# Odd-mixer layer norm moved to GpSimd, bias table built by one 33-row matmul, small loads gated on x, schedule constants retuned

A Trainium2 kernel in Tile, reviewed for correctness before it was run.

## The reference

~~~python
import math
import jax, jax.numpy as jnp
from jax import lax
import numpy as np
D_MODEL = 1024
BATCH = 1
SEQ = 512
DEPTH = 2
HEAD_DIM = 64
SC_WIDTH = 512
SC_TAPS = 3
DA_HEADS = 8
DA_WIDTH = DA_HEADS * HEAD_DIM
DA_PAIRS = ((128, 1), (512, 4), (2048, 16))
CC_WIDTH = 512
CC_TAPS = 31
SB_HEADS = 8
SB_WIDTH = SB_HEADS * HEAD_DIM
BLOCK_Q = 128
D_FF = 2816
FFN_TAPS = 3
REL_BUCKETS = 32
REL_MAX_DIST = 2048
EPS = 1e-6
N_EVEN = (DEPTH + 1) // 2
N_ODD = DEPTH // 2
EVEN_IN = 3 * SC_WIDTH + 3 * DA_WIDTH
EVEN_MIX = SC_WIDTH + DA_WIDTH
ODD_IN = 2 * CC_WIDTH + 3 * SB_WIDTH
ODD_MIX = CC_WIDTH + SB_WIDTH
kernel_name = "hybrid_shortconv_dilated_conformer_stickbreak"
def rms_norm(x, g):
    xf = x.astype(jnp.float32)
    y = xf * lax.rsqrt(jnp.mean(xf * xf, axis=-1, keepdims=True) + EPS)
    return (y * g.astype(jnp.float32)).astype(x.dtype)
def layer_norm(x, g, b):
    xf = x.astype(jnp.float32)
    mu = jnp.mean(xf, axis=-1, keepdims=True)
    var = jnp.mean(jnp.square(xf - mu), axis=-1, keepdims=True)
    y = (xf - mu) * lax.rsqrt(var + EPS) * g.astype(jnp.float32) + b.astype(jnp.float32)
    return y.astype(x.dtype)
def causal_dwconv(x, w):
    taps, c = w.shape
    return lax.conv_general_dilated(
        x, w[:, None, :].astype(x.dtype), window_strides=(1,),
        padding=((taps - 1, 0),), dimension_numbers=("NWC", "WIO", "NWC"),
        feature_group_count=c)
def t5_bucket(dist):
    max_exact = REL_BUCKETS // 2
    d = jnp.maximum(dist, 1).astype(jnp.float32)
    large = max_exact + (jnp.log(d / max_exact) / math.log(REL_MAX_DIST / max_exact)
                         * (REL_BUCKETS - max_exact)).astype(jnp.int32)
    large = jnp.minimum(large, REL_BUCKETS - 1)
    return jnp.where(dist < max_exact, dist, large)
def dilated_branch(q, k, v, span, dilation, rel_bias):
    b, s, h, dh = q.shape
    L = s // dilation
    n = b * dilation
    def to_sub(t):
        return jnp.swapaxes(t.reshape(b, L, dilation, h, dh), 1, 2).reshape(n, L, h, dh)
    def from_sub(t):
        t = t.reshape((b, dilation, L) + t.shape[3:])
        return jnp.swapaxes(t, 1, 2).reshape((b, s) + t.shape[3:])
    qs, ks, vs = to_sub(q), to_sub(k), to_sub(v)
    bq = math.gcd(BLOCK_Q, L)
    nb = L // bq
    kp = jnp.pad(ks, ((0, 0), (span, 0), (0, 0), (0, 0)))
    vp = jnp.pad(vs, ((0, 0), (span, 0), (0, 0), (0, 0)))
    idx = jnp.arange(nb)[:, None] * bq + jnp.arange(bq + span)[None, :]
    kb = kp[:, idx]
    vb = vp[:, idx]
    qb = qs.reshape(n, nb, bq, h, dh)
    logits = jnp.einsum("nbqhd,nbkhd->nbhqk", qb, kb) / math.sqrt(dh)
    rel = jnp.arange(bq)[:, None] - jnp.arange(bq + span)[None, :] + span
    valid = ((rel >= 0) & (rel <= span))[None] & ((idx - span) >= 0)[:, None, :]
    bias = rel_bias.astype(jnp.float32)[t5_bucket(jnp.clip(rel, 0, span) * dilation)]
    logits = logits + jnp.transpose(bias, (2, 0, 1))[None, None]
    logits = jnp.where(valid[None, :, None], logits, -jnp.inf)
    m = jnp.max(logits, axis=-1)
    p = jnp.exp(logits - m[..., None])
    den = jnp.sum(p, axis=-1)
    u = jnp.einsum("nbhqk,nbkhd->nbqhd", p, vb)
    m = jnp.transpose(m, (0, 1, 3, 2))
    den = jnp.transpose(den, (0, 1, 3, 2))
    return from_sub(u), from_sub(m), from_sub(den)
def stick_breaking(q, k, v):
    b, s, h, dh = q.shape
    nb = s // BLOCK_Q
    qb = jnp.moveaxis(q.reshape(b, nb, BLOCK_Q, h, dh), 1, 0)
    kpos = jnp.arange(s)
    def one_block(args):
        qi, start = args
        z = jnp.einsum("bqhd,bkhd->bhqk", qi, k) / math.sqrt(dh)
        qpos = start + jnp.arange(BLOCK_Q)
        before = (kpos[None, :] < qpos[:, None])[None, None]
        log_beta = jax.nn.log_sigmoid(z)
        log_rest = jnp.where(before, log_beta - z, 0.0)
        later = lax.cumsum(log_rest, axis=3, reverse=True) - log_rest
        a = jnp.where(before, jnp.exp(log_beta + later), 0.0)
        return jnp.einsum("bhqk,bkhd->bqhd", a, v)
    o = lax.map(one_block, (qb, jnp.arange(nb) * BLOCK_Q))
    return jnp.moveaxis(o, 0, 1).reshape(b, s, h, dh)
def even_mixer(h, w_in, w_out, w_sc, rel_bias):
    b, s, _ = h.shape
    p = h @ w_in
    o1 = SC_WIDTH
    o3 = 3 * SC_WIDTH
    gate_b, gate_c, xa, q, k, v = jnp.split(
        p, [o1, 2 * o1, o3, o3 + DA_WIDTH, o3 + 2 * DA_WIDTH], axis=-1)
    y_a = gate_b * causal_dwconv(gate_c * xa, w_sc)
    heads = lambda t: t.reshape(b, s, DA_HEADS, HEAD_DIM).astype(jnp.float32)
    q, k, v = heads(q), heads(k), heads(v)
    outs = [dilated_branch(q, k, v, win // dil, dil, rel_bias) for win, dil in DA_PAIRS]
    u = jnp.stack([o[0] for o in outs])
    m = jnp.stack([o[1] for o in outs])
    den = jnp.stack([o[2] for o in outs])
    wgt = jnp.exp(m - jnp.max(m, axis=0, keepdims=True))
    o = jnp.einsum("gbsh,gbshd->bshd", wgt, u) / jnp.sum(wgt * den, axis=0)[..., None]
    y_b = o.reshape(b, s, DA_WIDTH).astype(h.dtype)
    return jnp.concatenate([y_a, y_b], axis=-1) @ w_out
def odd_mixer(h, w_in, w_out, w_cc, b_cc, ln_g, ln_b):
    b, s, _ = h.shape
    p = h @ w_in
    c2 = 2 * CC_WIDTH
    a, gate, q, k, v = jnp.split(
        p, [CC_WIDTH, c2, c2 + SB_WIDTH, c2 + 2 * SB_WIDTH], axis=-1)
    g = a * jax.nn.sigmoid(gate)
    g = causal_dwconv(g, w_cc) + b_cc.astype(g.dtype)
    y_c = jax.nn.silu(layer_norm(g, ln_g, ln_b))
    heads = lambda t: t.reshape(b, s, SB_HEADS, HEAD_DIM).astype(jnp.float32)
    y_d = stick_breaking(heads(q), heads(k), heads(v)).reshape(b, s, SB_WIDTH).astype(h.dtype)
    return jnp.concatenate([y_c.astype(h.dtype), y_d], axis=-1) @ w_out
def conv_ffn(h, w_up, w_conv, b_conv, w_down):
    g, u = jnp.split(h @ w_up, 2, axis=-1)
    g = causal_dwconv(g, w_conv) + b_conv.astype(g.dtype)
    return (jax.nn.silu(g) * u) @ w_down
def setup_inputs(seed: int = 0) -> dict:
    key = jax.random.key(seed)
    ks = jax.random.split(key, 20)
    nrm = lambda k, shape, scale: jax.random.normal(k, shape, jnp.float32) * scale
    return {
        "x": nrm(ks[0], (BATCH, SEQ, D_MODEL), 1.0),
        "norm_g": 1.0 + nrm(ks[1], (DEPTH, 4, D_MODEL), 0.05),
        "rel_bias": nrm(ks[2], (REL_BUCKETS, DA_HEADS), 0.5),
        "w_in_even": nrm(ks[3], (N_EVEN, D_MODEL, EVEN_IN), D_MODEL ** -0.5),
        "w_out_even": nrm(ks[4], (N_EVEN, EVEN_MIX, D_MODEL), EVEN_MIX ** -0.5),
        "w_sc": nrm(ks[5], (N_EVEN, SC_TAPS, SC_WIDTH), SC_TAPS ** -0.5),
        "w_in_odd": nrm(ks[6], (N_ODD, D_MODEL, ODD_IN), D_MODEL ** -0.5),
        "w_out_odd": nrm(ks[7], (N_ODD, ODD_MIX, D_MODEL), ODD_MIX ** -0.5),
        "w_cc": nrm(ks[8], (N_ODD, CC_TAPS, CC_WIDTH), CC_TAPS ** -0.5),
        "b_cc": nrm(ks[9], (N_ODD, CC_WIDTH), 0.02),
        "ln_cc_g": 1.0 + nrm(ks[10], (N_ODD, CC_WIDTH), 0.05),
        "ln_cc_b": nrm(ks[11], (N_ODD, CC_WIDTH), 0.02),
        "w_up": nrm(ks[12], (DEPTH, D_MODEL, 2 * D_FF), D_MODEL ** -0.5),
        "w_ffn_conv": nrm(ks[13], (DEPTH, FFN_TAPS, D_FF), FFN_TAPS ** -0.5),
        "b_ffn_conv": nrm(ks[14], (DEPTH, D_FF), 0.02),
        "w_down": nrm(ks[15], (DEPTH, D_FF, D_MODEL), D_FF ** -0.5),
    }
def reference(x, norm_g, rel_bias, w_in_even, w_out_even, w_sc, w_in_odd, w_out_odd,
              w_cc, b_cc, ln_cc_g, ln_cc_b, w_up, w_ffn_conv, b_ffn_conv, w_down):
    for layer in range(DEPTH):
        h = rms_norm(x, norm_g[layer, 0])
        if layer % 2 == 0:
            i = layer // 2
            mix = even_mixer(h, w_in_even[i], w_out_even[i], w_sc[i], rel_bias)
        else:
            i = layer // 2
            mix = odd_mixer(h, w_in_odd[i], w_out_odd[i], w_cc[i], b_cc[i], ln_cc_g[i], ln_cc_b[i])
        x = x + rms_norm(mix, norm_g[layer, 1])
        h = rms_norm(x, norm_g[layer, 2])
        x = x + rms_norm(conv_ffn(h, w_up[layer], w_ffn_conv[layer], b_ffn_conv[layer], w_down[layer]),
                         norm_g[layer, 3])
    return x
_drawn_inputs = setup_inputs
def setup_inputs(seed=0):
    import zlib
    import numpy as np
    out = dict(_drawn_inputs(seed))
    spreads = {}
    factors = {'b_cc': 3.66, 'ln_cc_b': 7.483, 'b_ffn_conv': 3.616}
    for name, (base, spread) in spreads.items():
        noise = np.random.default_rng([zlib.crc32(name.encode()), seed]).standard_normal(out[name].shape)
        drawn = base * np.exp(spread * noise) if base else spread * noise
        out[name] = __import__('jax').numpy.asarray(drawn.astype(out[name].dtype))
    for name, factor in factors.items():
        out[name] = (out[name] * factor).astype(out[name].dtype)
    return out
~~~

## The kernel before

This version passed the check below.

Parts that the change does not touch are left out, as marked.

~~~python
import bisect
import math
from contextlib import ExitStack, contextmanager
import numpy as np
import concourse.bass as bass
import concourse.tile as tile
from concourse import mybir
from concourse.masks import make_identity
from concourse._compat import with_exitstack
F32 = mybir.dt.float32
F32R = mybir.dt.float32r
BF16 = mybir.dt.bfloat16
AF = mybir.ActivationFunctionType
ALU = mybir.AluOpType
PSUM = bass.MemoryType.PSUM
DRAM = bass.MemoryType.DRAM
P = 128
S = 512
NT = S // P
D = 1024
KD = D // P
DFF = 2816
NF = DFF // P
ROUNDS = ((0, 3), (3, 3), (6, 3), (9, 2))
NH = 8
HD = 64
EPS = 1e-6
NEG = -1e30
TW = 640
NB_T4 = 29
NB_T2 = 7
NB_RBC = 2
NB_WR = 4
NB_WH = 6
NWARM = 10
NG = 2
LEAD = 15.46
AHEAD = 0.01
KEEP_PJ = 0
KEEP_PP = 0
KEEP_Z = 1
KEEP_L = 1
LAG_B = 1.942
LAG_C = 6.9
EV_T0 = 14.58
EV_DT = 1.38
EV_END = 22.54
OD_T0 = 6.016
OD_DT = 3.526
OD_END = 67.469
LN_T = 158.491
C_T0 = [0.49, -22.57, 38.09, -3.42]
C_DT = [0.87, 1.0, 0.92, 1.06]
FIN_V = (1, 5, 7)
FIN = (0, 256, 512)
FIN_K = 1
FIN_X = 19.76
LAG_X = 2.62
LAG_T = 0.0
LEAD_R = 20.0
LAG_S = 1.22
O_PRE = ("g1", "a1", "q0", "k0")
O_ORDER = ("c0", "q0", "q1", "c1", "c2", "c3", "v", "q2", "q3")
POOL_CONV = (1, 3)
LEAD_S = 13.711
SIDE_T0 = 9.416
SIDE_DT = 7.98
PRE_G = ((0, 1), (1,))
OWN = ((False, False), (False, True))
NB_CP = 2
DMA_LAT = 1.75
DMA_BW = 0.36e6
DMA_END = 1.7
VO_NG = 0
VO_SC = VO_NG + 64
VO_CC = VO_SC + 12
VO_BCC = VO_CC + 124
VO_LNG = VO_BCC + 4
VO_LNB = VO_LNG + 4
VO_FC = VO_LNB + 4
VO_FB = VO_FC + 132
VW = VO_FB + 44
def o_col(n):
    return {"a": 0, "g": 4, "q": 8, "k": 12}[n[0]] + int(n[1])
class View:
    def __init__(self, t, steps, p, a, dt):
        self.t, self.steps, self.p, self.a, self.dt = t, steps, p, a, dt
    @property
    def shape(self):
        return (len(self.p),) + self.a.shape
    def step(self, name, *a, **k):
        return self.steps + ((name, a, k),)
# ... lines 93 to 139 left out
class Planned:
    def __init__(self, shape, dt, make, slots, keep, whole, psum):
        self.shape, self.dt, self.make, self.slots, self.keep = shape, dt, make, slots, keep
        self.whole, self.psum, self.real = whole, psum, None
        self.users, self.left, self.taken, self.end = [], 0, False, 0.0
    def view(self):
        a = np.arange(math.prod(self.shape[1:])).reshape(self.shape[1:])
        return View(self, (), range(self.shape[0]), a, self.dt)
class Task:
    def __init__(self, eng, key, no):
        self.eng, self.key, self.no = eng, key, no
        self.calls, self.cost, self.preds, self.succs, self.tiles = [], 0.0, set(), [], []
        self.func, self.bytes, self.fin, self.turn, self.port = None, 0, None, None, False
class Engine:
    def __init__(self, plan, name):
# ... lines 155 to 157 left out
LAT = {("tensor", "tensor"): 0.0, ("scalar", "scalar"): 0.0, ("vector", "vector"): 0.127,
       ("gpsimd", "gpsimd"): 0.102, ("gpsimd", "scalar"): 0.075, ("gpsimd", "vector"): 0.075,
       ("scalar", "vector"): 0.131, ("vector", "scalar"): 0.13, ("vector", "gpsimd"): 0.16}
TABLES = {"Exp": 1, "Silu": 2, "Sigmoid": 3}
class Plan:
# ... lines 163 to 167 left out
    def tile(self, pool, shape, dt, name, tag=None, bufs=1, keep=0, whole=False, psum=False):
        tag = tag or name
        slots = self.pools.setdefault(tag, Slots(bufs))
        def make():
            return pool.tile(list(shape), dt, tag=tag, name=name, bufs=bufs)
# ... lines 173 to 240 left out
    def order(self):
# ... lines 242 to 252 left out
        while len(out) < len(self.tasks):
            best = None
            for e, ts in ready.items():
                cand = []
                for t in ts:
# ... lines 258 to 260 left out
                    new = [x for x in t.tiles if not x.taken]
                    ok = True
                    for x in new:
                        f = x.slots.free
                        if len(f) <= x.keep or sum(y.slots is x.slots for y in new) > len(f):
                            ok = False
                            break
                        s = max(s, min(f) + 0.1)
# ... lines 269 to 277 left out
            if best is None:
                for e, ts in ready.items():
                    for t in sorted(ts, key=lambda t: t.key)[:6]:
                        print(e, t.key, t.calls[0][0], [(x.make.__closure__[2].cell_contents if 0 else x.shape, len(x.slots.free), x.keep) for x in t.tiles if not x.taken])
                raise RuntimeError("no task can start")
            s, t = best
            ready[t.eng].remove(t)
            for x in t.tiles:
                if not x.taken:
                    x.taken = True
                    f = x.slots.free
                    f.remove(min(f))
# ... lines 290 to 294 left out
            if t.bytes:
                now[t.eng] = s + (1.0 if t.eng == "gpsimd" else 0.45)
                dma = max(dma, s + DMA_LAT) + t.bytes / DMA_BW
                t.fin = dma + DMA_END
# ... lines 299 to 321 left out
def out_columns(a, k):
    return (k["out"] if "out" in k else a[0]).a.size
def cost(eng, m, a, k, t):
    out = k["out"] if "out" in k else a[0]
    ins = [v for v in list(a[1:]) + [v for n, v in k.items() if n != "out"] if isinstance(v, View)]
    if m == "dma_start":
        v = out if isinstance(out, View) else ins[0]
        t.bytes = 4 * v.a.size * len(v.p)
        return 0.0
    n = out.a.size
    psum = any(v.t.psum for v in ins)
    if eng == "tensor":
        if ins[0].dt == BF16:
            return 0.0133 + n * 0.4167e-3
        return max(0.109, 0.0133 + n * 0.4167e-3)
    if eng == "scalar":
        if len(a) > 2 and a[2].name in TABLES:
            t.func = a[2].name
        few = sum(v.a.size == 1 for v in ins)
        return n * 0.834e-3 + (0.051 if psum else 0.093) + 0.093 * few
    if eng == "vector":
        few = sum(v.a.size == 1 for v in ins)
        if m in ("memset", "reciprocal") or n <= 4:
            return n * 1.042e-3 + 0.065
        if m == "tensor_scalar" and not psum and not out.t.psum:
            return n * 0.521e-3 + 0.127
        return n * 1.042e-3 + (0.069 if not few or m == "tensor_tensor_reduce" else 0.129)
    if m == "memset":
        return 0.06 + n * 0.8e-3
    if n <= 4:
        return 0.3 + 0.165 * n
    return 0.147 + n * 2.105e-3
@with_exitstack
def trunk_kernel(ctx, tc, xT, vecs, relb, onehot, lnc, maskb,
                 wf, w1e, wve, woe, w1o, wvo, woo, wup, wdn, outT):
    nc = Plan(tc.nc)
    cpool = ctx.enter_context(tc.tile_pool(name="cpool", bufs=1))
    wpool = ctx.enter_context(tc.tile_pool(name="wpool", bufs=1))
    big = ctx.enter_context(tc.tile_pool(name="big", bufs=1))
    tmp = ctx.enter_context(tc.tile_pool(name="tmp", bufs=1))
    sml = ctx.enter_context(tc.tile_pool(name="sml", bufs=1))
    psd = ctx.enter_context(tc.tile_pool(name="psd", bufs=1, space=PSUM))
    dram = ctx.enter_context(tc.tile_pool(name="dram", bufs=1, space=DRAM))
    cnt = [0]
    def nm(s):
        cnt[0] += 1
        return f"{s}{cnt[0]}"
    def C(shape, dt, name):
        return nc.tile(cpool, shape, dt, name)
    def T4(shape=(P, 2, S), dt=F32R, n="t4", keep=0):
        return nc.tile(big, shape, dt, nm(n), "t4", NB_T4, keep)
    def T2(n="t2", shape=(P, S), dt=F32, keep=0):
        return nc.tile(tmp, shape, dt, nm(n), "t2", NB_T2, keep)
    def PB(n="ps", keep=0):
        return nc.tile(psd, (P, S), F32, nm(n), "ps", 8, keep, psum=True)
    def SM(n, w=NT):
        return nc.tile(sml, (P, w), F32, nm(n), n, 4)
    def RBC():
        return nc.tile(tmp, (P, S), F32, nm("rbc"), "rbc", NB_RBC)
    def vc(i):
        return vec[:, i:i + 1]
    identb, mk_sb = C((P, P), BF16, "identb"), C((P, P), BF16, "mk_sb")
    HV = ((0, S // 2), (S // 2, S))
    HEADS = ((0, slice(0, HD), slice(HD, P)), (1, slice(HD, P), slice(0, HD)))
    warm = C((P, S), BF16, "warm")
    nc.gpsimd.memset(warm, 0.0)
    wps = PB("warm")
    with nc.together():
        for _ in range(NWARM):
            nc.tensor.matmul(wps, warm[:, 0:P], warm, start=True, stop=True)
    mhalf = C((P, NT), F32, "mhalf")
    nc.vector.memset(mhalf, -0.5)
    vec = C((P, VW), F32, "vec")
    with nc.at(-5.0):
        nc.sync.dma_start(vec[:, 0:VO_SC], vecs[:, 0:VO_SC])
    nc.scalar.copy(C((P, NT), F32, "tbl"), mhalf)
    x_t = []
    def xtiles():
        ts = [T4((P, 2, S), F32, "x") for _ in range(KD // 2)]
        x_t[:] = [ts[k // 2][:, k % 2] for k in range(KD)]
    xtiles()
    ident = C((P, P), F32, "ident")
# ... lines 404 to 406 left out
    def wsplit(raw, wh, wl, sl):
        t = nc.scalar.copy(wh[:, sl], raw[:, sl])
        nc.vector.tensor_tensor(wl[:, sl], raw[:, sl], wh[:, sl].bitcast(F32), op=ALU.subtract)
        return t
    def wpair(n):
        w = nc.tile(wpool, (P, 2, n), F32R, nm("wp"), "wp", NB_WH)
        return w[:, 0], w[:, 1]
    def walloc(n):
        raw = nc.tile(wpool, (P, n), F32, nm("wr"), "wr", NB_WR)
        return raw, *wpair(n)
    def wchunk(src, n):
        if isinstance(src, Ahead):
            with nc.at(nc.t - LEAD_S):
                wh, wl = wpair(n)
                with nc.after(nc.main_at(nc.t)):
                    nc.in_turn(nc.sync.dma_start(wh.bitcast(F32), src.h))
                    nc.in_turn(nc.sync.dma_start(wl.bitcast(F32), src.l))
            return wh, wl
        with nc.at(nc.t - LEAD):
            raw, wh, wl = walloc(n)
            nc.in_turn(nc.sync.dma_start(raw, src))
            nc.in_turn(wsplit(raw, wh, wl, slice(0, n)), "split")
        return wh, wl
    class Ahead:
        def __init__(self, src):
            self.src = src
            self.h, self.l = (nc.tile(dram, (P, KD * P), F32, nm(t), whole=True) for t in ("dh", "dl"))
        def split(self):
            raw, wh, wl = walloc(KD * P)
            with nc.after(nc.main_at(nc.t)):
                nc.sync.dma_start(raw, self.src)
            wsplit(raw, wh, wl, slice(0, KD * P))
            nc.sync.dma_start(self.h, wh.bitcast(F32))
# ... lines 440 to 453 left out
    def kview(w):
        return w.rearrange("p (k c) -> p k c", c=P)
    def wtile(src, nk):
        wh, wl = wchunk(src, nk * P)
        return kview(wh), kview(wl)
    def mm3(ps, ah, al, bh, bl, first, last, more=False):
        with nc.together():
            for a, b, start, stop in ((ah, bh, first, False), (ah, bl, False, False), (al, bh, False, last)):
                nc.tensor.matmul(ps, a, b, start=start, stop=stop, skip_group_check=more)
    def kstep(ps, w, k, r, first, last, c0=0, c1=S):
        mm3(ps[:, c0:c1], w[0][:, k], w[1][:, k], r[:, 0, c0:c1], r[:, 1, c0:c1], first, last)
    def mm_tile(ps, w, rhs, nk, c0=0, c1=S):
        for k in range(nk):
            kstep(ps, w, k, rhs[k], k == 0, k == nk - 1, c0, c1)
    def split(dst_h, dst_l, src):
        nc.scalar.copy(dst_h, src)
        nc.vector.tensor_tensor(dst_l, src, dst_h.bitcast(F32), op=ALU.subtract)
    def col_sum(accs, ones, t0=0, t1=NT):
        ps = PB("st")
        with nc.together():
            for t in range(t0, t1):
                for i, a in enumerate(accs):
                    nc.tensor.matmul(ps[:, t:t + 1], a[:, t * P:(t + 1) * P], ones,
                                     start=(i == 0), stop=(i == len(accs) - 1))
        return ps
    def rsq(col, ps, t0=0, t1=NT):
        c0 = SM("c0")
        nc.vector.tensor_scalar(c0[:, t0:t1], ps[:, t0:t1], EPS, None, ALU.add)
        nc.gpsimd.tensor_tensor(col[:, t0:t1], c0[:, t0:t1], mhalf[:, t0:t1], ALU.pow)
    def bcast(col, t0=0, t1=NT):
        ps = PB("bc")
        with nc.together():
            for t in range(t0, t1):
                nc.tensor.matmul(ps[:, t * P:(t + 1) * P], col[:, t:t + 1].broadcast_to([P, P]), ident,
                                 start=True, stop=True)
        return ps
    def ng(l, i, k):
        return vc(VO_NG + (l * 4 + i) * KD + k)
    class Norm:
        def __init__(self):
            self.us = [T4(n="u") for _ in range(KD)]
            self.col = SM("col")
            self.bc = RBC()
        def rstd(self, accs, t0=0, t1=NT):
            rsq(self.col, col_sum(accs, onesd, t0, t1), t0, t1)
            pb = bcast(self.col, t0, t1)
            nc.scalar.copy(self.bc[:, t0 * P:t1 * P], pb[:, t0 * P:t1 * P])
    def make_u(nr, l, i, k, c0, c1):
        g, u, x = ng(l, i, k), nr.us[k], x_t[k]
        nc.scalar.activation(u[:, 0, c0:c1], x[:, c0:c1], AF.Copy, scale=g)
        nc.vector.scalar_tensor_tensor(u[:, 1, c0:c1], x[:, c0:c1], g, u[:, 0, c0:c1].bitcast(F32),
                                       op0=ALU.mult, op1=ALU.subtract)
    def sqadd(acc, y, k, c0, c1):
        if k == 0:
            nc.scalar.activation(acc[:, c0:c1], y[:, c0:c1], AF.Square)
            return
        sq = T2("sq")
        nc.scalar.activation(sq[:, c0:c1], y[:, c0:c1], AF.Square)
        nc.vector.tensor_tensor(acc[:, c0:c1], acc[:, c0:c1], sq[:, c0:c1], op=ALU.add)
    def group(pss, ws, nr, c0, c1):
        for k in range(KD):
            for ps, w in zip(pss, ws):
                kstep(ps, w, k, nr.us[k], k == 0, k == KD - 1, c0, c1)
        return nc.tasks[-1]
    def first_group():
        nr = Norm()
        ws = []
        pss = [PB("sg") for _ in range(4)]
        acc, first = T2("acc"), None
        for k in range(KD):
            with nc.at(nc.t - 2.0, 0.0):
                nc.in_turn(nc.sync.dma_start(x_t[k], xT[k]))
                make_u(nr, 0, 0, k, 0, S)
                if k % 2 == 0:
                    ws.append(walloc(2 * S))
                raw, wh, wl = ws[-1]
                c = (k % 2) * S
                cuts = (0, S // 2, S) if k == 0 else (0, S)
                for c0, c1 in zip(cuts[:-1], cuts[1:]):
                    nc.t += 0.01
                    sl = slice(c + c0, c + c1)
                    nc.in_turn(nc.sync.dma_start(raw[:, sl], wf[k, :, c0:c1]))
                    wsplit(raw, wh, wl, sl)
            for m, ps in enumerate(pss):
                sl = slice(c + m * P, c + (m + 1) * P)
                mm3(ps, wh[:, sl], wl[:, sl], nr.us[k][:, 0], nr.us[k][:, 1], k == 0, k == KD - 1)
            first = first or nc.tasks[-1]
            sqadd(acc, x_t[k], k, 0, S)
        with nc.after(first):
            nc.gpsimd.dma_start(vec[:, VO_SC:VW], vecs[:, VO_SC:VW])
        nr.first = first
        nr.rstd([acc])
        return nr, pss
    def post_rstd(col, accs, c0, c1):
        t0, t1 = c0 // P, c1 // P
        rsq(col, col_sum(accs, onesd, t0, t1), t0, t1)
        return bcast(col, t0, t1)
    def half_x(l, i_post, ys, bc, c0, c1, nr, nxt, scaled):
        for k in range(KD):
            y, x = ys[k], x_t[k]
            if scaled:
                nc.vector.tensor_tensor(y[:, c0:c1], y[:, c0:c1], bc[:, c0:c1], op=ALU.mult)
            else:
                nc.vector.scalar_tensor_tensor(y[:, c0:c1], y[:, c0:c1], ng(l, i_post, k), bc[:, c0:c1],
                                               op0=ALU.mult, op1=ALU.mult)
            nc.vector.tensor_tensor(x[:, c0:c1], x[:, c0:c1], y[:, c0:c1], op=ALU.add)
            make_u(nr, nxt[0], nxt[1], k, c0, c1)
    def turn_x(l, i_post, ys, sums, c0, c1, nr, nxt):
        ts = range(c0 // P, c1 // P)
        col = SM("pcol")
        for t in ts:
            tsl, c = slice(t, t + 1), SM("c0")
            nc.vector.scalar_tensor_tensor(c[:, tsl], sums[0][:, tsl], EPS, sums[1][:, tsl],
                                           op0=ALU.add, op1=ALU.add)
            nc.gpsimd.tensor_tensor(col[:, tsl], c[:, tsl], mhalf[:, tsl], ALU.pow)
            nc.scalar.activation(ys[t][:, 0], ys[t][:, 0], AF.Copy, scale=col[:, tsl])
            nc.vector.tensor_scalar(ys[t][:, 1], ys[t][:, 1], col[:, tsl], None, ALU.mult)
        n = c1 - c0
        for k in range(0, KD, 2):
            ps = PB("ty")
            with nc.together():
                for i in range(2):
                    q, c = divmod((k + i) * P, S)
                    for t in ts:
                        o = i * n + t * P - c0
                        nc.tensor.transpose(out=ps[:, o:o + P], in_=ys[t][:, q, c:c + P], identity=ident)
            for i in range(2):
                x = x_t[k + i][:, c0:c1]
                nc.vector.scalar_tensor_tensor(x, ps[:, i * n:(i + 1) * n], ng(l, i_post, k + i), x,
                                               op0=ALU.mult, op1=ALU.add)
# ... lines 584 to 587 left out
    def transition(l, i_post, ys, half, nxt, srcs):
        nr, acc = Norm(), T2("acc")
        pss = [PB("sg") for _ in srcs]
        xds = [nc.tile(dram, (P, S), F32, nm("xd")) for _ in range(KD)]
        update(l, i_post, ys, half, nr, nxt)
        ws = [wtile(s, KD) for s in srcs]
        for c0, c1 in HV:
            nr.first = group(pss, ws, nr, c0, c1)
            with nc.at(nc.t + LAG_S, 0.0):
                for k in range(KD):
                    sqadd(acc, x_t[k], k, c0, c1)
                nr.rstd([acc], c0 // P, c1 // P)
            if i_post == 1:
                for k in range(KD):
                    nc.sync.dma_start(xds[k][:, c0:c1], x_t[k][:, c0:c1])
        if i_post == 1:
            x_t[:] = xds
        return nr, pss
    def update(l, i_post, ys, half, nr=None, nxt=None):
# ... lines 607 to 619 left out
    def ytiles():
        ts = [T4((P, 2, S), F32, "y") for _ in range(KD // 2)]
        return [ts[k // 2][:, k % 2] for k in range(KD)]
    def finish_tile(l, i_post, ys, m, ps, c0, c1, acc, add, scaled, own):
        y = ys[m][:, c0:c1]
        src = y
        if add:
            nc.vector.tensor_tensor(y, y, ps[:, c0:c1], op=ALU.add)
        elif scaled:
            src = ps[:, c0:c1]
        else:
            nc.scalar.copy(y, ps[:, c0:c1])
# ... lines 632 to 686 left out
    def down(l, q0, nq, acts, ys, first, sums):
        last, h = bool(sums), S
        with nc.at(nc.t - LEAD_R, 0.0):
            raws = []
            for q in range(q0, q0 + nq):
                rs = [nc.tile(wpool, (P, D), F32, nm("wr"), "wr", NB_WR) if q == q0 else T4((P, D), F32, "wq")
# ... lines 693 to 700 left out
        X, Q = ([PB(n) for _ in range(2)] for n in ("dx", "dq"))
        Z = [PB("dz") for _ in range(2)]
        L, R = slice(0, h), slice(h, D)
# ... lines 704 to 749 left out
    def ffn(l, nr, pre, ys, side):
        for r, (q0, nq) in enumerate(ROUNDS):
# ... lines 752 to 767 left out
            for _ in down(l, q0, nq, acts, ys, r == 0, None):
                side.step()
    def proj(src, us):
        ps = PB("pj", KEEP_PJ)
        mm_tile(ps, wtile(src, KD), us, KD)
        return ps
    def v_proj(src, us, col):
        pss = [PB("pv", KEEP_PJ) for _ in range(NT)]
        for q in range(4):
# ... lines 777 to 784 left out
        for t in range(NT):
            v = T4((P, NH, 2, HD), F32R, "v")
            pv = pss[t].rearrange("p (h d) -> p h d", d=HD)
            nc.scalar.activation(v[:, :, 0], pv, AF.Copy, scale=col[:, t:t + 1])
            nc.vector.scalar_tensor_tensor(v[:, :, 1], pv, col[:, t:t + 1], v[:, :, 0].bitcast(F32),
                                           op0=ALU.mult, op1=ALU.subtract)
            vs.append(v.rearrange("p h a d -> p h (a d)"))
        return vs
    def qk_evac(ps, bc, scale, stack):
        t = ps
        if bc is not None:
            t = T2("qk")
            if scale is None:
                nc.vector.tensor_tensor(t, ps, bc, op=ALU.mult)
# ... lines 799 to 801 left out
    def stack_q(t):
        o = T4(n="qs")
        for h, own, other in HEADS:
            nc.scalar.copy(o[own, h], t[own])
            nc.vector.tensor_tensor(o[other, h], t[own], o[own, h].bitcast(F32), op=ALU.subtract)
        return o
    def stack_k(t):
        o, lo = T4(n="ks"), T4(n="kl")
        for h, own, other in HEADS:
            nc.scalar.copy(o[own, h], t[own])
            nc.vector.tensor_tensor(lo[own, h], t[own], o[own, h].bitcast(F32), op=ALU.subtract)
            for w in (o, lo):
                nc.sync.dma_start(w[other, h].bitcast(F32), w[own, h].bitcast(F32))
        return o, lo
    def scores(ps, h, i, q, k, last=True):
        par, n = h % 2, (i + 1) * P
        isl = slice(i * P, n)
        with nc.together():
            nc.tensor.matmul(ps[:, 0:n], q[:, par, isl], k[0][:, par, 0:n], start=True, stop=False)
            nc.tensor.matmul(ps[:, 0:n], q[:, par, isl], k[1][:, par, 0:n], start=False, stop=last)
            if not last:
                nc.tensor.matmul(ps[:, isl], identb, mk_sb, start=False, stop=True)
    def pt_split(pts, ps, i):
        isl = slice(i * P, (i + 1) * P)
# ... lines 826 to 837 left out
    def attention(rows, vs, qks, mix, t0, dt):
        for h in range(NH):
            pr, par = divmod(h, 2)
            pts = T4(n="pt"), T4(n="pt"), T4((P, 2, 2, S // 2), n="pt")
            for i in range(NT):
                with nc.at(t0 + dt * (h * NT + i), 0.0):
                    L = rows(h, i, *qks[pr])
                    nc.t += LAG_B * dt
                    ps = PB("tp")
                    with nc.together():
                        for j in range(i + 1):
                            nc.tensor.transpose(out=ps[:, j * P:(j + 1) * P], in_=L[:, j * P:(j + 1) * P],
                                                identity=ident)
                    pt_split(pts, ps, i)
            with nc.at(t0 + dt * (h * NT + NT + LAG_C), 0.0):
                po = PB("po")
                for j in range(NT):
                    with nc.together():
                        for a in range(2):
                            nc.tensor.matmul(po[:, j * P:S], vs[j][:, h], pt_rhs(pts, j, a),
                                             start=(j == 0 and a == 0), stop=(j == NT - 1 and a == 1))
                if par == 0:
                    yt = T2("yt")
                lo = T2("pvlo")
                nc.scalar.copy(lo[0:HD], po[HD:P])
                nc.vector.tensor_tensor(yt[par * HD:(par + 1) * HD], po[0:HD], lo[0:HD], op=ALU.add)
                if par == 1:
                    y = T4(n="yb")
                    split(y[:, 0], y[:, 1], yt)
                    mix[4 + pr] = y
    def mixer_even(nr, pre):
        us, col, bc = nr.us, nr.col, nr.bc
        mix = [None] * KD
        t0 = nc.t
        rb_sb = C((32, NH), F32, "rb_sb")
        oh_sb, lc_sb = T4((32, TW), F32, "oh"), T4((1, TW), F32, "lc")
        one8 = C((1, NH), F32, "one8")
        with nc.after(nr.first):
            nc.gpsimd.dma_start(rb_sb, relb)
            nc.gpsimd.dma_start(oh_sb, onehot)
            nc.gpsimd.dma_start(lc_sb, lnc)
            nc.vector.memset(one8, 1.0)
        zr = nc.tile(dram, (NH, TW), F32, "zr", whole=True)
        fr = T4((NH, TW), F32, "fr")
        for c0, cn in ((0, 512), (512, TW - 512)):
            ps = PB("fb")
            with nc.together():
                nc.tensor.matmul(ps[0:NH, 0:cn], rb_sb, oh_sb[:, c0:c0 + cn], start=True, stop=False)
                nc.tensor.matmul(ps[0:NH, 0:cn], one8, lc_sb[:, c0:c0 + cn], start=False, stop=True)
            nc.scalar.copy(fr[:, c0:c0 + cn], ps[0:NH, 0:cn])
        nc.gpsimd.dma_start(zr, fr)
        zs = []
        for h in range(NH):
            with nc.at(t0 + EV_T0 + EV_DT * NT * (h - 3)):
                zb = nc.tile(dram, (P, TW), F32, f"zb{h}", whole=True)
                nc.gpsimd.dma_start(zb, zr[h:h + 1].broadcast_to([P, TW]))
                if h % 2 == 0:
                    zt = T4((P, 2, S), F32, "zt", 1)
                src = zb.rearrange("p w -> (p w)")[P - 1:P - 1 + P * (TW - 1)]
                src = src.rearrange("(p w) -> p w", w=TW - 1)[:, 0:S]
                nc.gpsimd.dma_start(zt[:, h % 2], src)
                zs.append(zt[:, h % 2])
        def qk(pr, q=None, k=None):
            q = q or proj(w1e[12 + pr], us)
            a = qk_evac(q, bc, 0.125, stack_q)
            return a, qk_evac(k or proj(w1e[16 + pr], us), bc, None, stack_k)
        def sc(j, gc=None, xa=None):
            a, t = T2("gc"), T2("xa")
            nc.vector.tensor_tensor(a, gc or proj(w1e[4 + j], us), bc, op=ALU.mult)
            nc.vector.tensor_tensor(t, xa or proj(w1e[8 + j], us), bc, op=ALU.mult)
            nc.gpsimd.tensor_tensor(t, t, a, op=ALU.mult)
            cw = [vc(VO_SC + j * 3 + q) for q in range(3)]
            c = T2("scc")
            nc.scalar.activation(c, t, AF.Copy, scale=cw[2])
            nc.vector.scalar_tensor_tensor(c[:, 1:S], t[:, 0:S - 1], cw[1], c[:, 1:S],
                                           op0=ALU.mult, op1=ALU.add)
            nc.vector.scalar_tensor_tensor(c[:, 2:S], t[:, 0:S - 2], cw[0], c[:, 2:S],
                                           op0=ALU.mult, op1=ALU.add)
            nc.gpsimd.tensor_tensor(c, c, bc, op=ALU.mult)
            ff = T2("scf")
            nc.vector.tensor_tensor(ff, proj(w1e[j], us), c, op=ALU.mult)
            y = T4(n="ya")
            split(y[:, 0], y[:, 1], ff)
            mix[j] = y
# ... lines 922 to 929 left out
        def rows(h, i, q, k):
# ... lines 931 to 936 left out
            L = T2("L", keep=KEEP_L)
# ... lines 938 to 949 left out
    def mixer_odd(nr, pre):
# ... lines 951 to 953 left out
        banks = dict(zip(O_PRE, pre))
        onesc, ones, mk_f = C((P, 1), F32, "onesc"), RBC(), T2("mkf", (P, P))
        with nc.after(nr.first):
            nc.vector.tensor_copy(identb, ident)
            nc.vector.memset(onesc, 1.0 / 512)
            nc.gpsimd.dma_start(mk_f, maskb)
            nc.vector.tensor_copy(mk_sb, mk_f)
            nc.gpsimd.memset(ones, 1.0)
        scol, ncol = SM("scol"), SM("ncol")
        nc.vector.tensor_scalar(scol, col, 0.125, None, ALU.mult)
        nc.vector.tensor_scalar(ncol, col, -0.125, None, ALU.mult)
        gps = [T4((P, 2, S), F32, "gp") for _ in range(2)]
        ats = [T4((P, 2, S), F32, "ca") for _ in range(2)]
        gp = [gps[j // 2][:, j % 2] for j in range(4)]
        accs = [ats[j // 2][:, j % 2] for j in range(4)]
        def get(n):
            return banks.pop(n) if n in banks else proj(w1o_s[n], us)
        def glu(j):
            sg, g, acc = T2("sg"), gp[j], accs[j]
            nc.vector.tensor_tensor(sg, get(f"g{j}"), bc, op=ALU.mult)
            nc.scalar.activation(sg, sg, AF.Sigmoid)
            nc.vector.tensor_tensor(g, get(f"a{j}"), bc, op=ALU.mult)
            nc.gpsimd.tensor_tensor(g, g, sg, op=ALU.mult)
            def cw(q):
                return vc(VO_CC + j * 31 + q)
            pool = j in POOL_CONV
            with nc.at(t0 + C_T0[j]):
# ... lines 981 to 985 left out
                for d in range(1, 31):
                    nc.t += C_DT[j]
                    if pool:
                        pr = nc.tile(tmp, (P, S), F32, nm("cp"), "cp", NB_CP)
                        nc.scalar.activation(pr[:, 0:S - d], g[:, 0:S - d], AF.Copy, scale=cw(30 - d))
                        nc.gpsimd.tensor_tensor(acc[:, d:S], acc[:, d:S], pr[:, 0:S - d], op=ALU.add)
                    else:
                        nc.vector.scalar_tensor_tensor(ps[:, d:S], g[:, 0:S - d], cw(30 - d), ps[:, d:S],
# ... lines 994 to 997 left out
        for n in O_ORDER:
            if n == "v":
                vs = v_proj(wvo_s, us, col)
            elif n[0] == "c":
                glu(int(n[1]))
            else:
                pr = int(n[1])
                a = qk_evac(get(n), None, None, stack_q)
                qks[pr] = a, qk_evac(get("k" + n[1]), bc, None, stack_k)
        def rows(h, i, q, k):
            n = (i + 1) * P
            ps = PB("z", KEEP_Z)
            scores(ps, h, i, q, k, False)
            b, g = T2("b", keep=KEEP_L), ps
            nc.scalar.activation(b[:, 0:n], ps[:, 0:n], AF.Sigmoid, scale=scol[:, i:i + 1])
            nc.scalar.activation(g[:, 0:n], ps[:, 0:n], AF.Sigmoid, scale=ncol[:, i:i + 1])
            r = g[:, 0:n][:, ::-1]
            nc.vector.tensor_tensor_scan(r, r, ones[:, 0:n], 1.0, ALU.mult, ALU.mult)
            nc.vector.tensor_tensor(b[:, 0:n - 1], b[:, 0:n - 1], g[:, 1:n], op=ALU.mult)
            return b
        with nc.at(t0):
            attention(rows, vs, qks, mix, t0 + OD_T0, OD_DT)
        def total(ts, n):
            t = T2(n)
            nc.vector.tensor_tensor(t, ts[0], ts[1], op=ALU.add)
            nc.vector.tensor_tensor(t, t, ts[2], op=ALU.add)
            nc.vector.tensor_tensor(t, t, ts[3], op=ALU.add)
            return t
        with nc.at(t0 + LN_T):
            mcol, rcol = SM("mcol"), SM("rcol")
            ms = col_sum([total(accs, "asum")], onesc)
            nc.vector.tensor_copy(mcol, ms[:, 0:NT])
            mbc = bcast(mcol)
            sqs = []
            for j in range(4):
                nc.vector.tensor_tensor(accs[j], accs[j], mbc, op=ALU.subtract)
                sq = T2("lsq")
                nc.scalar.activation(sq, accs[j], AF.Square)
                sqs.append(sq)
            rsq(rcol, col_sum([total(sqs, "qsum")], onesc))
            rbc = bcast(rcol)
            for j in range(4):
                nc.vector.tensor_tensor(accs[j], accs[j], rbc, op=ALU.mult)
                f = T2("lnf")
                nc.scalar.activation(f, accs[j], AF.Silu, bias=vc(VO_LNB + j), scale=vc(VO_LNG + j))
                y = T4(n="yc")
                split(y[:, 0], y[:, 1], f)
                mix[j] = y
        nc.t += OD_END
        return mix
    def out_odd(mix, ys):
        acc, scaled = T2("acc"), 1 in PRE_G[0]
        n = KD - NG
        ws = [wtile(woo_s[m], KD) for m in range(n)]
        pss = [PB("pp", KEEP_PP) for _ in range(n)]
        for ks in ((4, 5), (6,), (7,)):
            for m in range(n):
                for k in ks:
                    kstep(pss[m], ws[m], k, mix[k], k == 4, False)
        for m in range(n):
            for k in range(4):
                kstep(pss[m], ws[m], k, mix[k], False, k == 3)
            finish_tile(1, 1, ys, m, pss[m], 0, S, acc, False, scaled, False)
        def steps(ps, w, c0, c1):
            mm_tile(ps, w, mix, KD, c0, c1)
        return halves(1, 1, ys, acc, woo_s, KD, steps, False, scaled, OWN[1][0]), scaled
    def ffn_srcs(l):
        return [wup[l, 0], wup[l, NF], wup[l, 1], wup[l, NF + 1]]
# ... lines 1066 to 1074 left out
    for l in range(2):
        mix = (mixer_odd if l else mixer_even)(nr, pre)
        ys = ytiles()
        half = out_odd(mix, ys) if l else last_proj(0, 1, woe, KD, mix, ys, False, 0 in PRE_G[0], OWN[0][0])
        nr, pre = transition(l, 1, ys, half, (l, 2), ffn_srcs(l))
        ys = [T4((P, 2, S), F32, "yt") for _ in range(NT)]
        half = ffn(l, nr, pre, ys, side)
        if l == 0:
# ... lines 1083 to 1087 left out
def _consts():
    import numpy as np
    w = np.arange(TW)
    d = 511 - w
    dd = np.maximum(d, 1).astype(np.float32)
    big = 16 + (np.log(dd / np.float32(16)) / np.float32(math.log(2048 / 16)) * np.float32(16)).astype(np.int32)
    b = np.where(d < 16, d, np.minimum(big, 31))
    onehot = np.zeros((32, TW), np.float32)
    lnc = np.full((1, TW), NEG, np.float32)
    for i in range(TW):
        if d[i] >= 0:
            onehot[b[i], i] = 1.0
            c = int(d[i] <= 128) + int(d[i] % 4 == 0) + int(d[i] % 16 == 0)
            if c:
                lnc[0, i] = math.log(c)
    r = np.arange(P)
    mask = np.where(r[:, None] <= r[None, :], NEG, 0.0).astype(np.float32)
    return onehot, lnc, mask
def _layout(inputs):
    import numpy as np
# ... lines 1108 to 1141 left out
_ORDER = ["xT", "vecs", "relb", "onehot", "lnc", "maskb", "wf", "w1e", "wve", "woe", "w1o", "wvo",
          "woo", "wup", "wdn"]
def kernel(**inputs):
# ... lines 1145 to 1152 left out
    for name in _ORDER:
        arr = lay[name]
        arrays[f"in_{name}_dram"] = arr
        args.append(nc.dram_tensor(f"in_{name}_dram", arr.shape, _mybir.dt.from_np(arr.dtype),
                                   kind="ExternalInput").ap())
    args.append(nc.dram_tensor("outT_dram", (KD, P, S), F32, kind="ExternalOutput").ap())
# ... lines 1159 to 1164 left out
~~~

## The change

The change takes load off VectorE in the odd mixer. The layer-norm sums, the mean subtraction and the rstd multiply go to GpSimd, and the two broadcasts are first copied from PSUM into SBUF by ScalarE. In the even mixer the log-count row becomes row 32 of the one-hot table, opposite a row of ones, so a single matmul replaces an accumulating pair. Three groups of small loads are held behind the arrival of chosen `x` tiles, so that they do not compete with the opening stream. The plan gets a price for `tensor_tensor_scan`, and its timing constants are retuned to match.

~~~diff
--- before.py
+++ after.py
@@ -40,18 +40,18 @@
 KEEP_PP = 0
 KEEP_Z = 1
 KEEP_L = 1
 LAG_B = 1.942
-LAG_C = 6.9
+LAG_C = 6.996
 EV_T0 = 14.58
 EV_DT = 1.38
 EV_END = 22.54
-OD_T0 = 6.016
-OD_DT = 3.526
-OD_END = 67.469
-LN_T = 158.491
-C_T0 = [0.49, -22.57, 38.09, -3.42]
-C_DT = [0.87, 1.0, 0.92, 1.06]
+OD_T0 = 2.922
+OD_DT = 4.225
+OD_END = 58.857
+LN_T = 139.505
+C_T0 = [0.43, -25.73, 38.09, -1.86]
+C_DT = [0.87, 1.04, 0.92, 1.06]
 FIN_V = (1, 5, 7)
 FIN = (0, 256, 512)
 FIN_K = 1
 FIN_X = 19.76
@@ -61,9 +61,9 @@
 LAG_S = 1.22
 O_PRE = ("g1", "a1", "q0", "k0")
 O_ORDER = ("c0", "q0", "q1", "c1", "c2", "c3", "v", "q2", "q3")
 POOL_CONV = (1, 3)
-LEAD_S = 13.711
+LEAD_S = 15.605
 SIDE_T0 = 9.416
 SIDE_DT = 7.98
 PRE_G = ((0, 1), (1,))
 OWN = ((False, False), (False, True))
@@ -342,8 +342,10 @@
     if eng == "vector":
         few = sum(v.a.size == 1 for v in ins)
         if m in ("memset", "reciprocal") or n <= 4:
             return n * 1.042e-3 + 0.065
+        if m == "tensor_tensor_scan":
+            return n * 2.12e-3 + 0.1
         if m == "tensor_scalar" and not psum and not out.t.psum:
             return n * 0.521e-3 + 0.127
         return n * 1.042e-3 + (0.069 if not few or m == "tensor_tensor_reduce" else 0.129)
     if m == "memset":
@@ -514,8 +516,11 @@
         for k in range(KD):
             for ps, w in zip(pss, ws):
                 kstep(ps, w, k, nr.us[k], k == 0, k == KD - 1, c0, c1)
         return nc.tasks[-1]
+    def hold(dst, src):
+        n = len(dst.p)
+        nc.gpsimd.tensor_copy(dst[:, 0:1], src[0:n, 0:1])
     def first_group():
         nr = Norm()
         ws = []
         pss = [PB("sg") for _ in range(4)]
@@ -539,8 +544,9 @@
                 mm3(ps, wh[:, sl], wl[:, sl], nr.us[k][:, 0], nr.us[k][:, 1], k == 0, k == KD - 1)
             first = first or nc.tasks[-1]
             sqadd(acc, x_t[k], k, 0, S)
         with nc.after(first):
+            hold(vec[:, VO_SC:VW], x_t[3])
             nc.gpsimd.dma_start(vec[:, VO_SC:VW], vecs[:, VO_SC:VW])
         nr.first = first
         nr.rstd([acc])
         return nr, pss
@@ -868,23 +874,22 @@
     def mixer_even(nr, pre):
         us, col, bc = nr.us, nr.col, nr.bc
         mix = [None] * KD
         t0 = nc.t
-        rb_sb = C((32, NH), F32, "rb_sb")
-        oh_sb, lc_sb = T4((32, TW), F32, "oh"), T4((1, TW), F32, "lc")
-        one8 = C((1, NH), F32, "one8")
+        rb_sb, oh_sb = C((33, NH), F32, "rb_sb"), T4((33, TW), F32, "oh")
         with nc.after(nr.first):
-            nc.gpsimd.dma_start(rb_sb, relb)
-            nc.gpsimd.dma_start(oh_sb, onehot)
-            nc.gpsimd.dma_start(lc_sb, lnc)
-            nc.vector.memset(one8, 1.0)
+            nc.vector.memset(rb_sb[32:33], 1.0)
+            hold(rb_sb[0:32], x_t[4])
+            nc.gpsimd.dma_start(rb_sb[0:32], relb)
+            hold(oh_sb, x_t[5])
+            nc.gpsimd.dma_start(oh_sb[0:32], onehot)
+            nc.gpsimd.dma_start(oh_sb[32:33], lnc)
         zr = nc.tile(dram, (NH, TW), F32, "zr", whole=True)
         fr = T4((NH, TW), F32, "fr")
         for c0, cn in ((0, 512), (512, TW - 512)):
             ps = PB("fb")
             with nc.together():
-                nc.tensor.matmul(ps[0:NH, 0:cn], rb_sb, oh_sb[:, c0:c0 + cn], start=True, stop=False)
-                nc.tensor.matmul(ps[0:NH, 0:cn], one8, lc_sb[:, c0:c0 + cn], start=False, stop=True)
+                nc.tensor.matmul(ps[0:NH, 0:cn], rb_sb, oh_sb[:, c0:c0 + cn], start=True, stop=True)
             nc.scalar.copy(fr[:, c0:c0 + cn], ps[0:NH, 0:cn])
         nc.gpsimd.dma_start(zr, fr)
         zs = []
         for h in range(NH):
@@ -1018,27 +1023,29 @@
         with nc.at(t0):
             attention(rows, vs, qks, mix, t0 + OD_T0, OD_DT)
         def total(ts, n):
             t = T2(n)
-            nc.vector.tensor_tensor(t, ts[0], ts[1], op=ALU.add)
-            nc.vector.tensor_tensor(t, t, ts[2], op=ALU.add)
-            nc.vector.tensor_tensor(t, t, ts[3], op=ALU.add)
+            nc.gpsimd.tensor_tensor(t, ts[0], ts[1], op=ALU.add)
+            nc.gpsimd.tensor_tensor(t, t, ts[2], op=ALU.add)
+            nc.gpsimd.tensor_tensor(t, t, ts[3], op=ALU.add)
             return t
         with nc.at(t0 + LN_T):
             mcol, rcol = SM("mcol"), SM("rcol")
             ms = col_sum([total(accs, "asum")], onesc)
             nc.vector.tensor_copy(mcol, ms[:, 0:NT])
-            mbc = bcast(mcol)
+            mbc = T2("mbc")
+            nc.scalar.copy(mbc, bcast(mcol))
             sqs = []
             for j in range(4):
-                nc.vector.tensor_tensor(accs[j], accs[j], mbc, op=ALU.subtract)
+                nc.gpsimd.tensor_tensor(accs[j], accs[j], mbc, op=ALU.subtract)
                 sq = T2("lsq")
                 nc.scalar.activation(sq, accs[j], AF.Square)
                 sqs.append(sq)
             rsq(rcol, col_sum([total(sqs, "qsum")], onesc))
-            rbc = bcast(rcol)
+            rbc = T2("lbc")
+            nc.scalar.copy(rbc, bcast(rcol))
             for j in range(4):
-                nc.vector.tensor_tensor(accs[j], accs[j], rbc, op=ALU.mult)
+                nc.gpsimd.tensor_tensor(accs[j], accs[j], rbc, op=ALU.mult)
                 f = T2("lnf")
                 nc.scalar.activation(f, accs[j], AF.Silu, bias=vc(VO_LNB + j), scale=vc(VO_LNG + j))
                 y = T4(n="yc")
                 split(y[:, 0], y[:, 1], f)
~~~

## The check

The check is the build for the chip, then a run in the instruction-level simulator with its race detector on. The run must end, and the outputs must be finite and agree with the reference within bounds. The ways it can end:

A. it passes
B. a data race: two accesses to the same memory (SBUF, PSUM or DRAM) that nothing orders, a PSUM bank conflict among them
C. a semaphore race: a wait that different increments can meet, or an increment or clear that is not ordered with a wait and can change what the wait sees
D. deadlock or hang: instructions wait on each other for ever, whether the build finds the cycle, the simulator stops, or the run times out
E. NaN or inf turns up in an output or on the way
F. wrong values: finite, but they differ from the reference by more than the check allows
G. a read of memory that was never written or still holds another tile's data, or an access out of bounds
H. the build refuses the kernel: no space, an operand or instruction that the hardware rules do not allow, or a check of the builder such as low-precision accumulation
I. the chip stops the program with an error

## The review, before the run

**GpSimd and PSUM.** This is the first hardware rule to test. The PSUM page of the Trainium skill says that GpSimd has no path to PSUM. `total` works on `T2` tiles and `accs`. `accs` are views of `ats`, which are `T4` SBUF tiles, and the `lsq` inputs are `T2`. The broadcasts do come from a PSUM bank, but `nc.scalar.copy(mbc, bcast(mcol))` and `nc.scalar.copy(rbc, bcast(rcol))` evacuate them first. No moved GpSimd operand is in PSUM. The add, subtract and multiply are fp32 in the same order as before.

**T2 slots, seven in all.** The new `mbc` and `lbc` add pressure beside the tail of attention.
- While the squares are live, the layer norm holds `mbc` and four `lsq`; then `qsum` joins. `mbc` dies after the fourth in-place subtraction, which itself needs no T2 slot.
- Attention can hold one `yt` for a pair of heads, a short-lived `pvlo`, and `b` tiles.
- `qsum` needs one slot beside four `lsq` and `yt`, which is six of seven. Any `b` in the way is released by its transposes, which do not depend on the layer norm.
- `b` carries `keep=KEEP_L` = 1, so it cannot take the last free slot. `lbc` is consumed by four in-place multiplies, which themselves need no T2 slot.

**PSUM banks, eight in all.** `out_odd` can hold six `pp` banks until `mix[0..3]` arrive from the layer norm, leaving two for `st`, `bc`, `z`, `tp` and `po`.
- The `bc` bank now waits for a T2 slot before its copy. By the slot count above one always comes free.
- `z` keeps one bank in reserve, so a `tp` can run and release a `b`.
- In the worst case, `po` waiting for `pvlo` and `bc` waiting for `lbc`, at most six `b` tiles exist and the seventh slot serves one of the two. No cycle was found.

**The 33-row matmul.** Every row of both operands is written.
- `rb_sb[32:33]` by the memset, `rb_sb[0:32]` by the DMA.
- `oh_sb[0:32]` and `oh_sb[32:33]` by two disjoint DMAs.
- The product is the one-hot bias plus 1.0 × `lnc`. NEG is still a finite -1e30, as in the removed second matmul.
- `start=True, stop=True` is right for a single matmul. The memset starts at partition 32, and K = 33 fits the array.

**`hold`.** It copies one column of an `x` tile into the destination, and the DMA then overwrites that column.
- The copy and DMA overlap on the same tile, so Tile orders the write after write. Readers follow the DMA.
- Shapes match: 128, 32 and 33 partitions, since `n = len(dst.p)`.
- `x_t` still holds the SBUF tiles here. It becomes DRAM views only in the later `transition`.
- The `x` loads are issued from `nc.sync` and wait on nothing from GpSimd, so the GpSimd queue cannot block itself.
- `vec[:, 0:VO_SC]`, already in use for the norm gains, is not touched.

**In-place GpSimd chains.** `t, t, ts[2]` and `accs[j], accs[j], mbc` depend on earlier GpSimd and ScalarE work through tiles, so Tile supplies the waits. The Square that reads `accs[j]` comes before the multiply that rewrites it.

**Constants.** `LEAD_S`, `OD_*`, `C_*`, `LN_T` and the scan cost change only the plan's order. Dependencies come from the views, and slots are counted before each emission. `LEAD_S` = 15.605 now slightly exceeds `LEAD` = 15.46, so prefetches of pre-split weights may take `wp` slots earlier. Their loads still go through `in_turn`. T4 pressure falls by one tile, since `lc_sb` is gone.

**Least trusted place.** The new order under tight `t2`, `ps` and `wp` counts deserves the least trust: a bad greedy choice would end in `no task can start`. The counts leave room. The removed pieces of `order()` are the part that cannot be checked.

Chances: A 87%, B 2%, C 1%, D 4%, E 1%, F 2%, G 1%, H 2%, I 0%.

Forecast: A.

## The result

The version passed the check. It also gave the right result on a Trainium2 chip.

## Which parts matter

Each of these was run through the same check:

- the change without its part at lines 44 to 44 (from `LAG_C = 6.9`) of the kernel before: passed the check
- the change without its part at lines 543 to 879 (from `nc.gpsimd.dma_start(vec[:, VO_SC:VW], vecs[:, VO_SC:VW])`) of the kernel before: gave wrong values ("output 0 (1, 512, 1024): relative error 1.520e-01 (under 2e-2 is asked for); farthest at (0, 0, 330): -4.119875907897949 for 2.446317672729492")

## Why

**The 33-row matmul.** This is the only place where a left-out run failed. The change makes the log-count row part of the one-hot table with `nc.gpsimd.dma_start(oh_sb[32:33], lnc)`. It puts a row of ones opposite with `nc.vector.memset(rb_sb[32:33], 1.0)`. One matmul with `start=True, stop=True` then yields the bias plus 1.0 × `lnc`, which is what the old pair accumulated. Rows 0 to 31 and row 32 of both operands are all written, so no row is read unwritten.

The run without the part at lines 543 to 879 puts back the 32-row tiles, `one8` and `lc_sb`, but keeps the single matmul. By reading, `lc_sb` is then loaded and never multiplied. The table loses the NEG entries, those for future positions among them, and the log counts. The result was wrong values, with a relative error of 1.520e-01, farthest at (0, 0, 330). Token 0 may attend only to itself, so a lost causal mask shows there. The allocation, the loads and the matmul must therefore move together. The shapes still agreed in the mixed version, so nothing refused it.

**`hold`.** The copy `nc.gpsimd.tensor_copy(dst[:, 0:1], src[0:n, 0:1])` writes column 0 of the destination, and the load that follows overwrites that column. Both are recorded accesses to one tile, so the load waits for the copy and readers wait for the load. The copy in turn waits for the `x` tile. Had a `hold` been written after its load, column 0 would keep `x` values: head 0's bias in `rb_sb`, or the first table column (not run). No run isolates `hold`, because the part left out above also removes the 33-row loads.

**GpSimd in the layer norm.** The Trainium skill's page on PSUM says that GpSimd cannot touch that memory. The sums read `accs`, views of `T4` tiles, and `lsq` tiles, all in SBUF. The broadcasts leave their bank first through `nc.scalar.copy(mbc, bcast(mcol))` and `nc.scalar.copy(rbc, bcast(rcol))`. Keeping `mbc = bcast(mcol)` as an operand of `nc.gpsimd.tensor_tensor` would have given GpSimd a PSUM input; that page says the compiler refuses such an instruction (not run). Each of these operations reads and writes the same partitions, so no core needs another core's rows.

**Slots.** The new `mbc` and `lbc` join seven `t2` slots. The first add into `qsum` needs only two of the squares, so `mbc` may still be live then; but the fourth `lsq` is written only after the last subtraction that reads `mbc`, so those two do not add up. Four `lsq`, `qsum` and one `yt` make six, as do `mbc`, three `lsq`, `qsum` and one `yt`. The `pvlo` of an odd head is released without asking for another slot; that of an even head is released by the add that first writes `yt`, so it needs the `yt` slot as well. `b` is planned with `keep=KEEP_L`. The build found an order, so `raise RuntimeError("no task can start")` was not reached with these constants.

**Constants.** The run with the old `LAG_C = 6.9` also passed, so that value is not needed for a right result. The other constants were not varied one by one.

The evidence does not settle whether `hold` or the retuned constants gain any time, whether other constants would still find slots, or how the layer norm part behaves when removed. The left-out body of `order()` is known only by its outcome.

## On a chip

The result says that this version was also right on a Trainium2 chip, so correctness there is shown for the run reported. A simulator pass by itself would leave open the real landing times of loads and the measured speed of the GpSimd chains; no time on the chip is shown. That GpSimd is about half as fast as VectorE for two-input work rests on the Trainium skill's page on GPSIMD.

## The review in hindsight

The forecast was right. Three steps decided it: following `mbc` and `rbc` out of PSUM before any GpSimd operation, counting the `t2` and `ps` slots at the tail of attention, and checking that "Every row of both operands is written" for the 33-row matmul. The last is the place where a partial version gave wrong values.

The review ranked the planner's slot order as "Least trusted place", and named `no task can start` as its failure. The runs shown point elsewhere: the one variant that failed did so in the values, at the pairing of table rows with the single matmul. The review rightly found the whole edit safe there; it did not say what a half-applied edit would lose, though the removed `one8` and `lc_sb` line in the diff shows it.

The slot count also passes over some `T2` tiles: `asum`, `lnf` and `acc` in `out_odd`. By reading, `asum` is finished before `mbc` is written and `lnf` comes after the squares are summed. From the code shown, `acc` is handed to `finish_tile` only after the steps over `mix[0..3]`, so after the layer norm's squares are gone. None of them adds to the count of six. The sentence about six `b` tiles and a seventh slot is terse and does not place `yt`.

## What to carry to other kernels

When an accumulating pair of matmuls is folded into one with an extra contraction row, check the allocation, the fill of both operands and the start and stop flags as one edit: a version with only half of it built, ran and gave wrong values. When elementwise work moves to GpSimd, trace each operand to its memory, because GpSimd cannot reach PSUM and a broadcast made there must first be copied to SBUF. Where a scheduling constant is only a planning key, a different value may pass just as well, as the run with the old `LAG_C` did.
